# A change to a kernel

A Trainium2 kernel in Tile. Each change is traced through the code before it is run; then its result is given, and at the end why.

## The inputs

From the reference program:

~~~python
D_MODEL = 1024
BATCH = 1
SEQ = 512
DEPTH = 2
GRID_W = 64
CTX_LEN = 256
N_MIXERS = 2
N_ATTN_LAYERS = (DEPTH + N_MIXERS - 1) // N_MIXERS
N_RET_LAYERS = DEPTH // N_MIXERS
HEAD_DIM = 64
N_HEADS = D_MODEL // HEAD_DIM
N_KV_HEADS = N_HEADS // 4
GQA_GROUP = N_HEADS // N_KV_HEADS
WINDOW = 128
ATTN_BLOCK = 128
ATTN_PROJ = (N_HEADS + 2 * N_KV_HEADS) * HEAD_DIM
RET_HEADS = D_MODEL // 256
RET_QK_DIM = D_MODEL // RET_HEADS
RET_V_DIM = 2 * D_MODEL // RET_HEADS
RET_VWIDTH = 2 * D_MODEL
RET_CHUNK = 128
RET_PROJ = 2 * D_MODEL + 2 * RET_VWIDTH
D_FF = -(-8 * D_MODEL // (3 * 256)) * 256
ROPE_BASE = 10000.0
EPS = 1e-6
NEG_INF = -1e30
kernel_name = 'hybrid_swa_sink_retention_dit'
_drawn_inputs = setup_inputs
def setup_inputs(seed: int = 0) -> dict:
    key = jax.random.key(seed)
    ks = jax.random.split(key, 19)
    f32 = jnp.float32
    def nrm(k, shape, scale):
        return jax.random.normal(k, shape, f32) * scale
    gamma = 1.0 - 2.0 ** (-5.0 - np.arange(RET_HEADS))
    decay_init = jnp.asarray(np.log(gamma / (1.0 - gamma)), dtype=f32)
    return {
        'x': nrm(ks[0], (BATCH, SEQ, D_MODEL), 1.0),
        'c': nrm(ks[1], (BATCH, D_MODEL), 1.0),
        'ctx': nrm(ks[2], (BATCH, CTX_LEN, D_MODEL), 1.0),
        'c_ctx': nrm(ks[3], (D_MODEL,), 1.0),
        'ada_w': nrm(ks[4], (DEPTH, D_MODEL, 6 * D_MODEL), 0.5 * D_MODEL ** -0.5),
        'ada_b': nrm(ks[5], (DEPTH, 6 * D_MODEL), 0.02),
        'norm1_g': 1.0 + nrm(ks[6], (DEPTH, D_MODEL), 0.02),
        'norm2_g': 1.0 + nrm(ks[7], (DEPTH, D_MODEL), 0.02),
        'ffn_w_in': nrm(ks[8], (DEPTH, D_MODEL, 2 * D_FF), D_MODEL ** -0.5),
        'ffn_w_out': nrm(ks[9], (DEPTH, D_FF, D_MODEL), D_FF ** -0.5),
        'attn_w_qkv': nrm(ks[10], (N_ATTN_LAYERS, D_MODEL, ATTN_PROJ), D_MODEL ** -0.5),
        'attn_q_norm': 1.0 + nrm(ks[11], (N_ATTN_LAYERS, HEAD_DIM), 0.02),
        'attn_k_norm': 1.0 + nrm(ks[12], (N_ATTN_LAYERS, HEAD_DIM), 0.02),
        'attn_sink': nrm(ks[13], (N_ATTN_LAYERS, N_HEADS), 0.5),
        'attn_w_o': nrm(ks[14], (N_ATTN_LAYERS, N_HEADS * HEAD_DIM, D_MODEL), (N_HEADS * HEAD_DIM) ** -0.5),
        'ret_w_qkvg': nrm(ks[15], (N_RET_LAYERS, D_MODEL, RET_PROJ), D_MODEL ** -0.5),
        'ret_decay_logit': decay_init[None, None, :] + nrm(ks[16], (N_RET_LAYERS, 2, RET_HEADS), 0.01),
        'ret_gn_g': 1.0 + nrm(ks[17], (N_RET_LAYERS, RET_VWIDTH), 0.02),
        'ret_w_o': nrm(ks[18], (N_RET_LAYERS, RET_VWIDTH, D_MODEL), RET_VWIDTH ** -0.5),
    }
def setup_inputs(seed=0):
    import zlib
    import numpy as np
    out = dict(_drawn_inputs(seed))
    spreads = {}
    factors = {'norm1_g': 7.681,
     'norm2_g': 6.412,
     'attn_q_norm': 8.0,
     'attn_k_norm': 8.0,
     'attn_sink': 8.0,
     'ret_gn_g': 8.0}
    for name, (base, spread) in spreads.items():
        noise = np.random.default_rng([zlib.crc32(name.encode()), seed]).standard_normal(out[name].shape)
        drawn = base * np.exp(spread * noise) if base else spread * noise
        out[name] = jnp.asarray(drawn.astype(out[name].dtype))
    for name, factor in factors.items():
        out[name] = (out[name] * factor).astype(out[name].dtype)
    return out
~~~

## The kernel

This version passes the check below. Parts that the changes do not touch are left out, as marked.

~~~python
import math
from contextlib import ExitStack
import concourse.bass as bass
import concourse.tile as tile
from concourse import mybir
from concourse._compat import with_exitstack
F32 = mybir.dt.float32
F32R = mybir.dt.float32r
BF16 = mybir.dt.bfloat16
AF = mybir.ActivationFunctionType
ALU = mybir.AluOpType
P = 128
D = 1024
KT = D // P
SX = 512
SC = 256
# ... lines 17 to 27 left out
HALVES = (slice(0, 256), slice(256, 512))
C_ADAB = 0
# ... lines 30 to 42 left out
def dit_kernel(ctx, tc, xT, cT, crow, small, consts, masks, tabs0, tabs1, jtab, adaQ, adaN, adaT, wst, out):
    nc = tc.nc
    mult, add, sub = ALU.mult, ALU.add, ALU.subtract
    PSUM = bass.MemoryType.PSUM
    NTOK = (SX, SC)
    grid = ctx.enter_context(tc.tile_pool(name="grid", bufs=1, side="right"))
    nc.vector.memset(grid.tile([P, 56], F32, name="off_grid"), 0.0)
    cp = ctx.enter_context(tc.tile_pool(name="cp", bufs=1, reuse_waits="tile"))
    rp = ctx.enter_context(tc.tile_pool(name="rp", bufs=1, reuse_waits="tile"))
    psJ = ctx.enter_context(tc.tile_pool(name="psJ", bufs=1, reuse_waits="tile", space=PSUM))
    def T(pool, cols, tag, bufs, dt=F32):
        return pool.tile([P, cols], dt, tag=tag, bufs=bufs, name=tag)
    def pj(n=512):
        return T(psJ, 512, "pj", 2)[:, :n]
# ... lines 57 to 63 left out
    mods = {(l, s): cp.tile([P, 6, 8], F32, name=f"mod{l}{s}") for l in range(2) for s in range(2)}
# ... lines 65 to 75 left out
    def after(ins, others):
        for o in others:
            tc.add_manual_dep(ins.ins, o.ins.name, order, reason="table set turn")
    def ln_exp_turn():
        pre = nc.scalar.preload_act_table_set("natural_log_exp_and_others")
        after(pre, turn["silu"])
        turn.update(pre=pre, lnexp=[], silu=[])
    def lnexp(*args, **kw):
        ins = nc.scalar.activation(*args, **kw)
        after(ins, [turn["pre"]])
        turn["lnexp"].append(ins)
        return ins
    def silu(out_, in_):
        ins = nc.scalar.activation(out_, in_, AF.Silu)
        after(ins, turn["silu"][:1] or turn["lnexp"])
        turn["silu"].append(ins)
    def fold_gain(l, s, which, d0=0, d1=8):
        g0 = (2 * l + which) * 8
        nc.vector.scalar_tensor_tensor(acol[l, s, which][:, d0:d1], mods[l, s][:, 3 * which + 1, d0:d1], 1.0,
                                       gm2[:, g0 + d0:g0 + d1], add, mult)
    wpos, wsel, ring = [0], [0], []
    def w_raw(pool=None, bufs=2):
        raw = T(pool or rp, 1024, "wraw", bufs)
        nc.sync.dma_start(raw, wst[wpos[0]])
# ... lines 100 to 102 left out
        bufs = own
# ... lines 104 to 109 left out
    def next_w(pool, own=2, raw=None, behind=(), late=()):
        raw = raw or w_raw()
        w = w_parts(pool, own)
        after(split(raw, *w, behind), late)
# ... lines 114 to 129 left out
    def split(t, hi, lo, behind=()):
        after(nc.scalar.copy(hi, t), behind)
        return nc.vector.tensor_tensor(lo, t, hi, op=sub)
    def load_stream(s, engines=(nc.sync, nc.sync)):
# ... lines 134 to 142 left out
        else:
            for k in range(0, KT, 2):
                t = T(rp, 512, "res", 12)
                nc.sync.dma_start(t.rearrange("p (a n) -> p a n", a=2), cT[:, k:k + 2, :])
                res += [t[:, 0:SC], t[:, SC:2 * SC]]
# ... lines 148 to 150 left out
    def t_hn(n):
        return T(rp, 512, "hn", 2)[:, :n]
    def t_y(s):
        return T(rp, NTOK[s], f"y{s}", 1)
    def neg_half_rstd(y, z, tot, count, behind=()):
        after(lnexp(y, tot, AF.Ln, scale=1.0 / count, bias=eps), behind)
        lnexp(y, y, AF.Exp, scale=-0.5)
        ins = nc.scalar.activation(z, y, AF.Square, scale=0.5 / math.sqrt(count))
# ... lines 159 to 162 left out
    def add_square(s, k, t, c=slice(None), eng=nc.vector, tmp=t_sq, fresh=True):
# ... lines 164 to 167 left out
        sq = tmp(NTOK[s])[:, c]
# ... lines 169 to 171 left out
    def rms(s, c=slice(None), bank=pj, behind=()):
# ... lines 173 to 175 left out
        after(nc.tensor.matmul(tot, ones, y, start=True, stop=True), behind)
# ... lines 177 to 182 left out
    def h_tiles(s):
        hi = t_h(s)
        if s == 0:
            return hi, t_h(s)
        return hi[:, 0:SC], hi[:, SC:2 * SC]
    def modulate(l, s, which, k, res, h, c=slice(None), t=None, behind=()):
        y = ssq[s][:, c]
        if t is None:
            t = t_hn(y.shape[1])
        after(nc.vector.scalar_tensor_tensor(t, res[k][:, c], acol[l, s, which][:, k:k + 1], y, mult, mult), behind)
        hi, lo = h[0][:, c], h[1][:, c]
        b = mods[l, s][:, 3 * which, k:k + 1]
        nc.scalar.activation(hi, t, AF.Identity, bias=b)
        return nc.vector.scalar_tensor_tensor(lo, t, b, hi, add, sub)
# ... lines 197 to 202 left out
    def gated_add(s, l, part, d, o, res):
        return nc.vector.scalar_tensor_tensor(res[d], o, mods[l, s][:, part, d:d + 1], res[d], mult, add)
# ... lines 205 to 210 left out
    def ada_tile(l, part, d, streams, cr, behind, room):
# ... lines 212 to 214 left out
        for s in streams:
            junk = T(rp, 1024, "y0", 1, BF16) if l else T(room, 1024, "junk", 1, BF16)
            res.append(nc.vector.tensor_tensor_reduce(junk, w, cr[:, s * 1024:(s + 1) * 1024], 1.0,
                                                      sm_t[:, C_ADAB + l * 48 + j:C_ADAB + l * 48 + j + 1], mult, add,
                                                      mods[l, s][:, part, d:d + 1]))
            after(res[-1], behind)
# ... lines 221 to 235 left out
    after(nc.scalar.preload_act_table_set("silu_and_others"), turn["lnexp"])
    def unit_load(u):
        w = []
        for kk in range(4):
            w.append(T(st_p, 1024, "adan", 8))
            nc.sync.dma_start(w[kk], adaN[u, kk])
        return [t[:, a * 512:(a + 1) * 512] for t in w for a in range(2)]
    def ada_unit(u, w, bank=pT, ccol=ccol):
# ... lines 244 to 251 left out
        def finish():
# ... lines 253 to 255 left out
            for s in range(2):
                nc.vector.tensor_tensor(mods[0, s][:, part, d0:d0 + 4], tv[:, s, :],
# ... lines 258 to 265 left out
    def ada_quarter(q, w, fill):
# ... lines 267 to 281 left out
        bias = sm_t[:, C_ADAB:C_ADAB + 16].rearrange("p (f d) -> p f d", f=2)[:, :, 2 * q:2 * q + 2]
        def columns(s):
            col = mods[0, s][:, 0:2, 2 * q:2 * q + 2]
            nc.vector.tensor_tensor(col, tv[:, s, 0], bias, op=add)
# ... lines 286 to 297 left out
    def load_w(pool, tag, bufs):
        raw.append(T(pool, 1024, tag, bufs))
        nc.sync.dma_start(raw[-1], wst[wpos[0]])
# ... lines 301 to 304 left out
    def split_low():
        i = lows.pop(0)
        nc.vector.tensor_tensor(wkv[i][1], raw[i], wkv[i][0], op=sub)
    lows = [0, 1, 2, 3]
# ... lines 309 to 320 left out
    mtmp = [t_hn(min(4, NM - i) * P) for i in range(0, NM, 4)]
# ... lines 322 to 328 left out
    kvx = [pj(), pj()]
# ... lines 330 to 333 left out
    def squares0(s):
        for k in range(KT):
            add_square(s, k, res0[s][k], tmp=(lambda n: T(st_p, 512, "hs", 3)[:, :n], lambda n: T(st_p, SC, "sc", 2)[:, :n])[s])
# ... lines 337 to 341 left out
    def hidden0(s, *ks, between=()):
        y, ts = ssq[s], []
        for k in ks:
# ... lines 345 to 351 left out
            nc.scalar.activation(h[s][k][0], ts[-1], AF.Identity, bias=mods[0, s][:, 0, k:k + 1])
        for b in between:
            b()
        for k, t in zip(ks, ts):
            nc.vector.scalar_tensor_tensor(h[s][k][1], t, mods[0, s][:, 0, k:k + 1], h[s][k][0], add, sub)
    def keys(s, q):
        for j in range(2):
            o = kvx[j] if s == 0 else kvc[:, j * SC:(j + 1) * SC]
# ... lines 360 to 365 left out
    def values(s, q, tiles=None):
        first = None
        for t in tiles or ((0, 1, 2, 3), (4, 5))[s]:
            tok = slice((t - 4 * s) * P, (t - 4 * s) * P + P)
            o = kvv[t // 2][:, t % 2 * 256:t % 2 * 256 + 256]
            for k in (2 * q, 2 * q + 1):
                cs = slice((k % 4) * 256, (k % 4) * 256 + 256)
                (whi, wlo), (hi, lo) = wkv[2 + q // 2], h[s][k]
                for i, (a, b) in enumerate(((hi, whi), (hi, wlo), (lo, whi))):
# ... lines 375 to 378 left out
    with tc.manual_schedule(engines={mybir.EngineType.PE, mybir.EngineType.DVE, mybir.EngineType.Activation}):
        for n in (SX, SX, SX, SX, 256):
# ... lines 381 to 384 left out
        busy(SX)
# ... lines 386 to 431 left out
    kx, kc = {}, {}
# ... lines 433 to 435 left out
    for a, b, o in zip(kn, ksq, (kvx[0], kvc, kvx[1])):
        nc.scalar.activation(b, o, AF.Square)
        nc.scalar.activation(a, o, AF.Identity, scale=qk_gain[:, 1:2])
# ... lines 439 to 450 left out
    def key_parts(e, src, tag="k", bufs=8):
# ... lines 452 to 456 left out
        nc.vector.tensor_tensor(k1[64:128, :], src, hi_same, op=sub)
        nc.vector.tensor_tensor(k2[0:64, :], src, hi_same, op=sub)
        return k1, k2
    q, stats = {}, {}
    def make_q(j, raw=None):
# ... lines 462 to 464 left out
        else:
            rows = [[T(ap, 656, "pr", PRB, F32R)[:, :512] for _ in range(2)] for _ in range(2)]
            for i, (hi, lo) in enumerate(rows):
                split(raw[:, i * 512:(i + 1) * 512], hi, lo)
# ... lines 469 to 471 left out
        def part(s, k0, k1):
            if k0 == 0:
                o[s] = pj(NTOK[s])
            for k in range(k0, k1):
                mm3(o[s], parts_of(k), h[s][k], k == 0, k == KT - 1)
        def shape(s):
            n = NTOK[s]
            sq, qn = t_sq(n), t_hn(n)
            nc.scalar.activation(qn, o[s], AF.Identity, scale=qk_gain[:, 0:1])
# ... lines 481 to 491 left out
            else:
                qa, qb = qa[:, 0:SC], qa[:, SC:2 * SC]
            nc.scalar.copy(qa[0:64, :], qn[0:64, :])
            nc.scalar.copy(qb[64:128, :], qn[64:128, :])
            nc.vector.tensor_tensor(qa[64:128, :], qn[0:64, :], qa[0:64, :], op=sub)
            nc.vector.tensor_tensor(qb[0:64, :], qn[64:128, :], qb[64:128, :], op=sub)
            q[2 * j, s] = qa
            q[2 * j + 1, s] = qb
        def norms():
            tot = pj(12)
# ... lines 502 to 509 left out
            for e in range(2):
                hd = 2 * j + e
                nc.vector.tensor_scalar(ue[:, e], ue[:, e], nsink[:, hd:hd + 1], -4.0 / HD, op0=mult, op1=mult)
                stats[hd] = qs
# ... lines 514 to 524 left out
    with tc.manual_schedule(engines={mybir.EngineType.PE}):
        after(values(0, 2), [last_key])
# ... lines 527 to 535 left out
        for e in range(2):
            k1, k2 = key_parts(e, kn[1], "kc", 4)
            kc[e], kc[2 + e] = ((k1[:, c], k2[:, c]) for c in HALVES)
# ... lines 539 to 544 left out
    vt = []
    for t in range(6):
        v = T(akv, 256, "v", 6)
        nc.scalar.copy(v, kvv[t // 2][:, t % 2 * 256:t % 2 * 256 + 256])
        vt.append(v)
# ... lines 550 to 555 left out
    class Block:
# ... lines 557 to 562 left out
        def score(self, i):
            g, s, b, n = self.g, self.s, self.b, len(self.keys) * P
            hd, nl = 4 * g + i, len(self.lk) * P
# ... lines 566 to 568 left out
            qt = q[hd, s][:, b * P:(b + 1) * P]
            pt = T(ap, 656, "pr", PRB)[:, :n + 1]
            top = stats[hd][:, 1, c + hd % 2:c + hd % 2 + 1]
            nc.gpsimd.tensor_copy(pt[:, n:n + 1], top)
            lo, x0 = st[:, i % 2:i % 2 + 1], self.lk[0] * P if nl else 0
            if nl == 384:
                runs = [(nl, SC, 5 * P, [(0, SC, kc)]), (0, nl, 2 * P, [(0, nl, kx)])]
            elif nl == 0:
                runs = [(0, SC, 5 * P, [(0, SC, kc)])]
            elif b == 0:
                runs = [(0, n, 3 * P, [(0, nl, kx), (nl, SC, kc)])]
            else:
                runs = [(0, n, 0, [(0, SC, kc), (SC, nl, kx)])]
            for c0, w, m0, parts in runs:
                bank = pS()[:, :w]
                for p0, pw, kk in parts:
                    for r in range(2):
                        keys = kk[g][r] if kk is kc else kk[g][r][:, x0:x0 + pw]
                        nc.tensor.matmul(bank[:, p0:p0 + pw], qt, keys, start=r == 0, stop=r == 1)
                nc.vector.tensor_tensor_reduce(pt[:, c0:c0 + w], bank, mask[:, m0:m0 + w], 1.0, top, add, ALU.min, lo)
                top = lo
# ... lines 590 to 592 left out
            y = stats[hd][:, 0, c:c + 2]
            nc.vector.scalar_tensor_tensor(st[:, 2:4], st[:, 0:2], -1.0, y, mult, mult)
            for e in range(2):
                pt = self.pr[i - 1 + e]
                lnexp(pt, pt, AF.Exp, scale=y[:, e:e + 1], bias=st[:, 2 + e:3 + e], accum_out=st[:, 4 + e:5 + e])
# ... lines 598 to 614 left out
        def output(self):
            g, s, b = self.g, self.s, self.b
            O = pO()[:, :256]
            for ki, (t, tt) in enumerate(zip(self.keys, self.tt)):
                vg = vt[t][:, g * HD:(g + 1) * HD]
# ... lines 620 to 624 left out
            if g == NKV - 1:
# ... lines 626 to 628 left out
                for e in range(2):
                    hi, lo = o_t[s][2 * g + e]
                    cs = slice(b * P, b * P + P)
                    split(O[:, e * P:e * P + P], hi[:, cs], lo[:, cs])
# ... lines 633 to 645 left out
    def splits_o(g, s, bp):
        def head(e):
            def go(behind):
# ... lines 649 to 651 left out
                hi, lo = o_t[s][2 * g + e]
                cs = slice(bp * 256, bp * 256 + 256)
                split(src, hi[:, cs], lo[:, cs], behind)
# ... lines 655 to 667 left out
    after(nc.scalar.activation(t1, dec, AF.Abs), [turn["pre"]])
    lnexp(t1, t1, AF.Exp, scale=-1.0)
# ... lines 670 to 687 left out
    def context_out(d, w):
        o = pj(SC)
# ... lines 690 to 699 left out
    for g in range(NKV):
        final = g == NKV - 1
        for i, (s, b) in enumerate((latent + context, latent + context, mixed, late)[g]):
# ... lines 703 to 706 left out
            if (g, i) >= SPLIT_AT:
                first = len(parts_o) == 18
                for _ in range(PARTS_AT[g, i]):
                    parts_o.pop(0)([copy])
# ... lines 711 to 722 left out
    WIDE = SX + SC
    THIRDS = (slice(0, 384), slice(384, WIDE))
# ... lines 725 to 729 left out
    for d4 in range(0, KT, 4):
# ... lines 731 to 734 left out
        for d in range(d4, d4 + 4):
            o = pj(SX)
# ... lines 737 to 739 left out
            if (0, d) in WO_ADA:
                last_ada = ada_tile(0, *ada_wo.pop(0), (0, 1), cr, [ins], wo_p)
        for d in range(d4, d4 + 4) if d4 else ():
            ins = context_out(d, w[d - d4])
            if d == 4:
                after(last_ada[1], [ins])
# ... lines 746 to 749 left out
    def product(o, a, b, c0, first):
        for k in range(4):
            ws = slice(c0 + k * P, c0 + (k + 1) * P)
            (whi, wlo), (xhi, xlo) = (t[:, ws] for t in b), a(k)
            for i, (p, r) in enumerate(((whi, xhi), (wlo, xhi), (whi, xlo))):
                nc.tensor.matmul(o, p, r, start=first and k + i == 0, stop=k == 3 and i == 2,
                                 skip_group_check=not first)
    def quarter_sums(g, u, behind=()):
        l_, r_ = slice(0, 512), slice(512, 1024)
        after(nc.vector.tensor_tensor(g[:, l_], u[:, l_], g[:, l_], op=sub), behind)
        nc.vector.tensor_tensor(u[:, l_], u[:, r_], u[:, l_], op=sub)
        nc.vector.tensor_tensor(u[:, r_], u[:, r_], g[:, l_], op=sub)
        nc.vector.tensor_tensor(g[:, r_], g[:, r_], u[:, r_], op=sub)
    for s in range(2):
        fold_gain(0, s, 1)
    F = ExitStack()
    psF = F.enter_context(tc.tile_pool(name="psF", bufs=1, reuse_waits="tile", space=PSUM))
    Q = ExitStack()
    hq = Q.enter_context(tc.tile_pool(name="hq", bufs=1, reuse_waits="tile", side="right"))
    fp = F.enter_context(tc.tile_pool(name="fp", bufs=1, reuse_waits="tile"))
    quarter = lambda: T(hq, 768, "aq", 20, F32R)
    parts = lambda t: (t[:, 0:384], t[:, 384:768])
    bank = lambda n: T(psF, 512, n, 2)[:, 0:384]
    fp32 = [T(ep, 2 * WIDE, "act", 5) for _ in range(4)]
    tm = [fp32[k % 4][:, k // 4 * WIDE:(k // 4 + 1) * WIDE] for k in range(KT)]
    A = {(k, 0): parts(T(ep, 768, "aq", 8, F32R)) for k in range(KT)}
    A.update({(k, 1): parts(quarter()) for k in range(KT)})
    def latent_shape():
        h1 = THIRDS[0]
        for k in range(KT):
            t, b, (hi, lo) = tm[k], mods[0, 0][:, 3, k:k + 1], A[k, 0]
            nc.vector.scalar_tensor_tensor(t[:, 0:SX], xr[k], acol[0, 0, 1][:, k:k + 1], ssq[0], mult, mult)
            ins = nc.scalar.activation(hi, t[:, h1], AF.Identity, bias=b)
            end = nc.vector.scalar_tensor_tensor(lo, t[:, h1], b, hi, add, sub)
        return ins, end
    context_shifts = []
# ... lines 786 to 792 stand in the diff
                ins = nc.scalar.activation(t, t, AF.Identity, bias=mods[0, s][:, 3, k:k + 1])
                if s:
                    context_shifts.append(ins)
                else:
                    after(ins, [last_shape])
            split(tm[k][:, THIRDS[1]], *A[k, 1])
    park = T(fp, 2048, "crow", 1)
    def token_sums():
# ... lines 801 to 806 stand in the diff
            nc.vector.tensor_tensor(park[:, k * 384:(k + 1) * 384], t2[:, h1], t1[:, h1], op=sub)
            for n, t in ((1, t2[:, h2]), (3, t1[:, h2]), (2, t1[:, h1])):
                S[n, k] = parts(quarter())
                split(t, *S[n, k])
    def last_sum():
        for k in range(4):
            S[4, k] = parts(quarter())
            split(park[:, k * 384:(k + 1) * 384], *S[4, k])
    S = {}
    operand = {"11": lambda k: A[k, 0], "12": lambda k: A[k + 4, 0], "22": lambda k: A[k + 4, 1],
               **{n: (lambda k, n=n: S[n, k]) for n in (1, 2, 3, 4)}}
    def new_act():
        return T(ep, 2 * WIDE, "act", 5, F32R)
    def finish_half(a, i, t, up):
        nc.vector.tensor_tensor(t, t, up, op=mult)
        c = THIRDS[i]
        return split(t, a[:, c], a[:, c.start + WIDE:c.stop + WIDE])
    def project_half(w, i, tag):
        o = bank(tag)
        project(w, [A[k, i] for k in range(KT)], o)
        return o
    def gate_half(w, i):
        t = t_hn(384)
        silu(t, project_half(w, i, "X"))
        return t
    def plain(w, ts=()):
        a = new_act()
        ts = [*ts, *(gate_half(w[0], i) for i in range(len(ts), 2))]
        for i in range(2):
            finish_half(a, i, ts[i], project_half(w[1], i, "Y"))
        return a
    def first_two(w, w1):
        a, ts = new_act(), []
        for i in range(2):
            X, Y = bank("X"), bank("Y")
# ... lines 842 to 845 left out
            if i == 0:
                for shift in context_shifts:
                    after(shift, turn["silu"][-1:])
# ... lines 849 to 853 left out
    def ada_next(behind):
        if ada_q:
            ada_tile(*ada_q.pop(0), cr, [behind], fp)
    def seven():
        g, u = raw_turn(), raw_turn()
        l_, r_ = slice(0, 512), slice(512, 1024)
        b11 = w_parts(fp, 1)
        split(g, *b11)
        t1 = T(fp, 512, "bhi", 1, F32R), T(fp, 512, "blo", 1, F32R)
        nc.vector.tensor_tensor(g[:, l_], u[:, l_], g[:, l_], op=sub)
        split(g[:, l_], *t1)
        nc.vector.tensor_tensor(g[:, l_], u[:, r_], g[:, l_], op=sub)
        nc.vector.tensor_tensor(g[:, r_], g[:, r_], g[:, l_], op=sub)
        b24 = w_parts(fp, 1)
        half = split(g, *b24)
        nc.vector.tensor_tensor(u[:, l_], u[:, r_], u[:, l_], op=sub)
        b3 = w_parts(fp, 1)
        split(u, *b3)
        if cr:
            ada_next(half)
        X, Y, Z = bank("X"), bank("Y"), bank("Z")
        c11, c12, c22, c21 = t_hn(384), t_hn(384), t_sq(384), t_sq(384)
# ... lines 876 to 894 left out
    streams = ((0, xr, slice(0, SX)), (1, cres, slice(SX, WIDE)))
    ctx_sum = []
    def square_and_stats(s, d, t):
# ... lines 898 to 900 left out
        if d == 1:
            ln_exp_turn()
            rms(0)
            ctx_sum.append(pj(SC))
        for k in ((d - 2,) if 1 < d < KT - 1 else range(KT - 3, KT) if d == KT - 1 else ()):
            sq = t_sq(SC)
            nc.scalar.activation(sq, cres[k], AF.Square)
            nc.tensor.matmul(ctx_sum[0], ones, sq, start=k == 0, stop=k == KT - 1, skip_group_check=True)
    def spare_w(late=()):
        raw, w = w_raw(), (T(fp, 1024, "wraw", 1, F32R), T(fp, 1024, "adaw", 1, F32R))
        after(split(raw, *w), late)
        return w
    def output(acts, final):
# ... lines 914 to 916 left out
        def one(s, res, c, d):
            while len(w) * nd <= d:
                w.append(spare_w() if final and len(w) == 2 else next_w(fp, 1, raw_turn()))
            wd = w[d // nd]
            o = bank("X" if final else "Z")[:, 0:SC] if s else pj()
            for k in range(gsz):
                c0 = k * nd * P + (d % nd) * P
                mm3(o, (wd[0][:, c0:c0 + P], wd[1][:, c0:c0 + P]),
                    (acts[k][:, c], acts[k][:, c.start + WIDE:c.stop + WIDE]), k == 0, k == gsz - 1)
# ... lines 926 to 938 left out
    def unit(u):
# ... lines 940 to 945 left out
        return ada_unit(u, w, pj, columns)
# ... lines 947 to 959 left out
    for gsz in FFN_GROUPS:
        acts = []
        for i in range(gsz):
            if f < PLAIN:
                acts.append(first[f])
                if f == 1:
                    ends.pop(0)()
            else:
# ... lines 968 to 971 left out
                if f == PLAIN:
                    ends.pop(0)()
# ... lines 974 to 976 left out
                    ada_next(end)
            if i == 0 and prev is not None:
                output(prev, False)
            f += 1
        prev = acts
    assert not ada_q
    Q.close()
    H = ExitStack()
    hpool[0] = H.enter_context(tc.tile_pool(name="hR", bufs=1, reuse_waits="tile", side="right"))
    wsel[0] = 0
    output(prev, True)
    F.close()
    E.close()
    for l, s, w in ((1, 0, 0), (1, 1, 0), (1, 0, 1)):
        fold_gain(l, s, w)
    R = ExitStack()
    hS = H.enter_context(tc.tile_pool(name="hS", bufs=1, reuse_waits="tile", side="right"))
    psR = R.enter_context(tc.tile_pool(name="psR", bufs=1, reuse_waits="tile", space=PSUM))
    qw = R.enter_context(tc.tile_pool(name="qw", bufs=1, reuse_waits="tile"))
    qa = R.enter_context(tc.tile_pool(name="qa", bufs=1, reuse_waits="tile"))
    qp = R.enter_context(tc.tile_pool(name="qp", bufs=1, reuse_waits="tile"))
    W4 = lambda n: T(psR, 512, n, 2)
    hpool[1] = qp
    h_sum = [(T(hS, 512, "sA", 16, F32R), T(hS, 512, "sA", 16, F32R)) for _ in range(KT)]
    h_first = [T(hpool[0], 512, "aq", 12, F32R) for _ in range(4)]
    h_rest = [(T(hpool[0], 512, "aq", 12, F32R), T(hpool[0], 512, "aq", 12, F32R)) for _ in range(4)]
    chunk_base = wpos[0]
    def chunk(i, own=False):
        raw = T(qw, 1024, "wx", 4) if own else T(rp, 1024, "wraw", 2)
        nc.sync.dma_start(raw, wst[i])
        return raw
    def split_chunk(raw, behind=()):
# ... lines 1009 to 1015 stand in the diff
        def of(n):
            if isinstance(n, int):
                return lambda k: [a[:, HALVES[n % 2 if n < 3 else n == 3]] for a in sums[2 * k + (n in (2, 3))]]
            return lambda k: first(4 * (n[1] == "2") + k, int(n[0]) - 1)
        return of
    def token_sums(hm, part, sh2, sums, behind=()):
        q1, q2 = HALVES
        shift = mods[1, 0][:, part]
        nc.vector.tensor_tensor(sh2[:, 0:4], shift[:, 0:4], shift[:, 4:8], op=add)
        for k in range(4):
            t1, t2 = hm[k], hm[k + 4]
            after(nc.vector.scalar_tensor_tensor(t2[:, q2], t1[:, q2], sh2[:, k:k + 1], t2[:, q2], add, add), behind)
            nc.vector.tensor_tensor(t1[:, q2], t1[:, q1], t1[:, q2], op=sub)
            nc.vector.scalar_tensor_tensor(t1[:, q1], t2[:, q2], shift[:, k:k + 1], t1[:, q1], sub, sub)
            mid = split(t1, *sums[2 * k + 1])
            nc.vector.scalar_tensor_tensor(t2[:, q1], t2[:, q1], shift[:, k + 4:k + 5], t1[:, q1], add, sub)
            other_sums.append((t2, *sums[2 * k]))
        return mid
    def other_parts():
        while other_sums:
            split(*other_sums.pop(0))
    def first_quarters(k, half):
        if k < 4:
            return h_first[k][:, 0:SC], h_first[k][:, SC:2 * SC]
        return [a[:, HALVES[half]] for a in h_rest[k - 4]]
    quarter_of = operands(first_quarters, h_sum)
    def latent_norm(ks, behind=()):
        b, y = mods[1, 0], ssq[0]
        for k in ks:
            hm.append(t_qk(F32))
            t = hm[k]
            after(nc.vector.scalar_tensor_tensor(t, xr[k], acol[1, 0, 0][:, k:k + 1], y, mult, mult), behind)
            c = HALVES[0] if k < 4 else slice(0, SX)
            hi, lo = first_quarters(k, 0) if k < 4 else h_rest[k - 4]
            nc.scalar.activation(hi, t[:, c], AF.Identity, bias=b[:, 0, k:k + 1])
            nc.vector.scalar_tensor_tensor(lo, t[:, c], b[:, 0, k:k + 1], hi, add, sub)
    h_ctx = []
    def context_norm(behind):
        ssq[1] = t_y(1)
        neg_half_rstd(ssq[1], t_sq(SC), ctx_sum[0], D, behind)
        h, last = norm_mod(1, 1, 0, cres)
        h_ctx.extend(h)
        return last
    def context_half(i):
        return lambda k: h_ctx[4 * i + k]
    def product_q(o, a, w, first):
        for k in range(4):
            xhi, xlo = a(k)
            for e in range(2):
                ws = slice(k * 256 + e * P, k * 256 + e * P + P)
                for i, (p, r) in enumerate(((w[0], xhi), (w[1], xhi), (w[0], xlo))):
                    ins = nc.tensor.matmul(o[:, e * SC:(e + 1) * SC], p[:, ws], r, start=first and k + e + i == 0,
                                           stop=k == 3 and i == 2, skip_group_check=True)
        return ins
    def product_v(os, a, w, first, tiles=(0, 1), by_k=False):
        for t, k in ((t, k) for k in range(4) for t in tiles) if by_k else ((t, k) for t in tiles for k in range(4)):
            tok = slice(t * P, t * P + P)
            whi, wlo = (p[:, k % 2 * 512:k % 2 * 512 + 512] for p in w[k // 2])
            xhi, xlo = (x[:, tok] for x in a(k))
            for i, (p, r) in enumerate(((xhi, whi), (xhi, wlo), (xlo, whi))):
# ... lines 1076 to 1090 stand in the diff
        jt = T(qp, 1152, "rj", 1)
        nc.sync.dma_start(jt, jtab)
        lf, lb = lg[:, hd:hd + 1], lg[:, 4 + hd:5 + hd]
        nlb = dcol[:, 3, hd:hd + 1]
        dx, dcx, dt_ = T(qa, 896, "dx", 1), T(qa, 640, "dcx", 1), t_hn(256)
        after(lnexp(dx[:, 512:896], jt[:, 128:512], AF.Exp, scale=lf), behind)
        lnexp(dx[:, 0:384], jt[:, 0:384], AF.Exp, scale=nlb, bias=dcol[:, 2, hd:hd + 1])
        lnexp(dt_[:, 0:128], jt[:, 640:768], AF.Exp, scale=lf)
        lnexp(dt_[:, 128:256], jt[:, 768:896], AF.Exp, scale=lb)
        nc.vector.tensor_tensor(dt_, dt_, jt[:, 896:1152], op=mult)
        nc.vector.tensor_tensor(dx[:, 384:512], dt_[:, 0:128], dt_[:, 128:256], op=add)
# ... lines 1102 to 1108 stand in the diff
            strip_sums.extend(sums)
        return dx, dcx
    strip_sums = []
    def rope_tables():
        t = T(qp, 1152, "rj", 1)[:, 0:1024]
        nc.sync.dma_start(t.rearrange("p (a n) -> p a n", a=2), tabs1)
        return t[:, 0:512], t[:, 512:1024]
    def first_weights_v(hd):
        return [split_chunk(chunk(chunk_base + 16 * hd + 4 + i)) for i in range(2)]
    def values_first(w, by_k=False):
        Y = [W4("Z"), W4("Z")]
        ins = product_v(Y, quarter_of("11"), w, True, by_k=by_k)
        vt = [T(rp, 512, "res", 12) for _ in range(4)]
        for t in range(2):
            nc.scalar.copy(vt[t], Y[t])
        return w, Y, vt, ins
    def context_values(w):
        c = [pj(), pj()]
        product_v(c, context_half(0), w, True)
        return c
    latent_norm(range(2))
    wsel[0] = 2
    b11 = first_weights_v(0)
    latent_norm(range(2, KT), [last_split[0]])
    b11, Yv, vt, ins = values_first(b11, True)
    normed = context_norm([ins])
    for hd in range(RH):
        bq = chunk_base + 16 * hd
        bv, bg = bq + 4, bq + 8
        def other_values():
            b21 = [split_chunk(chunk(bv + i)) for i in (2, 3)]
            Xv = [W4("X"), W4("X")]
            product_v(Xv, quarter_of("12"), b21, True)
            for t in range(2):
                nc.vector.tensor_tensor(vt[t], vt[t], Xv[t], op=add)
            c = cv if hd else context_values(b11)
            product_v(c, context_half(1), b21, False)
            vt.extend((T(rp, 512, "y0", 1), T(qp, 512, "vc", 1)))
            for t in range(2):
                nc.scalar.copy(vt[4 + t], c[t])
        if hd == 0:
            other_values()
        r11, r21 = chunk(bq), chunk(bq + 1)
        k11, k21 = split_chunk(r11), split_chunk(r21)
        if hd == 0:
            sums = token_sums(hm, 0, T(qp, 64, "sh2", 1), h_sum, [normed])
            dx, dcx = strips(0, [sums])
        cos1, sin1 = rope_tables()
        Y, X, kc = W4("Y"), W4("X"), W4("X")
        kt, qt = [[T(qa, 512, "gate", 4) for _ in range(2)] for _ in range(2)]
        halves = lambda o: enumerate((o[:, 0:SC], o[:, SC:2 * SC]))
        product_q(Y, quarter_of("11"), k11, True)
        for e, o in halves(Y):
            nc.scalar.copy(kt[e][:, HALVES[0]], o)
        product_q(X, quarter_of("12"), k21, True)
        later = [nc.vector.tensor_tensor(kt[e][:, HALVES[0]], kt[e][:, HALVES[0]], o, op=add)
                 for e, o in halves(X)]
# ... lines 1166 to 1175 stand in the diff
        w2 = split_chunk(r11, () if hd else [sums])
        other_parts()
        nc.vector.tensor_tensor(r21, r21, r11, op=sub)
        nc.vector.tensor_tensor(r11, q22, r11, op=sub)
        w1 = split_chunk(r11)
        first = [] if hd else [last_split[0]]
# ... lines 1182 to 1189 stand in the diff
            nc.scalar.copy(qt[e][:, HALVES[0]], o)
        product_q(Y2, quarter_of(1), w1, True)
        for e, o in halves(Y2):
            nc.scalar.copy(qt[e][:, HALVES[1]], o)
        product_q(Y, quarter_of(3), w3, False)
        for e, o in halves(Y):
            nc.vector.tensor_tensor(qt[e][:, HALVES[1]], qt[e][:, HALVES[1]], o, op=add)
        product_q(Y2, quarter_of(4), w22, False)
        for e, o in halves(Y2):
            nc.vector.tensor_tensor(qt[e][:, HALVES[0]], qt[e][:, HALVES[0]], o, op=add)
# ... lines 1200 to 1207 stand in the diff
        for i in range(2):
            g12.append(chunk(bg + i, True))
            g22 = chunk(bg + 2 + i, True)
            v11.append(chunk(bv + i))
# ... lines 1212 to 1223 stand in the diff
            nc.scalar.copy(gate[t], Yv[t])
# ... lines 1225 to 1241 stand in the diff
                khi, klo = kk[i]
                qhi, qlo = qh[i]
                nc.tensor.matmul(so, khi[:, tok], qhi, start=i == 0, stop=False)
                nc.tensor.matmul(so, khi[:, tok], qlo, start=False, stop=False)
                nc.tensor.matmul(so, klo[:, tok], qhi, start=False, stop=i == 1)
            sd = t_hn(SX)
            dec_ap = dx[:, 384 - 128 * mm:896 - 128 * mm] if s == 0 else dcx[:, 128 - 128 * mm:640 - 128 * mm]
            nc.vector.scalar_tensor_tensor(sd, so, 1.0 / 16.0, dec_ap, mult, mult)
            ss = T(qw, 1024, "wx", 4, F32R)
            split(sd, ss[:, 0:512], ss[:, 512:])
            return (v[:, 0:512], v[:, 512:]), (ss[:, 0:512], ss[:, 512:])
        def accumulate(m, v, sc):
            for n in range(4):
                ns = slice(n * P, n * P + P)
                nc.tensor.matmul(ov[n], sc[0][:, ns], v[0], start=m == 0, stop=False)
# ... lines 1257 to 1262 stand in the diff
            accumulate(m - 1, *pend)
            pend = cur
        accumulate(5, *pend)
# ... lines 1266 to 1272 stand in the diff
        last = hd == RH - 1
        product_v(Zg, quarter_of(1), w1, True)
        for t in range(2):
            nc.vector.tensor_tensor(gate[2 + t], gate[2 + t], Zg[t], op=add)
        product_v(Zg, quarter_of(4), w22, False, (0,))
        if hd:
            ln_exp_turn()
        small_t = T(rp, 256, "y1", 1)
        mv = small_t[:, 0:64]
        mean, var = mv[:, 0:8:2], mv[:, 1:8:2]
        r, z = mv[:, 8:12], mv[:, 12:16]
        for n in range(4):
            bst = small_t[:, 64 + 16 * n:70 + 16 * n]
            nc.vector.bn_stats(bst, ov[n])
            nc.vector.bn_aggr(mv[:, 2 * n:2 * n + 2], bst)
        lnexp(r, var, AF.Ln, bias=eps)
        lnexp(r, r, AF.Exp, scale=-0.5)
        nc.vector.tensor_tensor(z, r, r, op=mult)
        nc.vector.scalar_tensor_tensor(z, var, EPS, z, add, mult)
        nc.vector.tensor_scalar(z, z, -0.5, 1.5, op0=mult, op1=add)
        nc.vector.tensor_tensor(r, r, z, op=mult)
        for n in (2, 3, 0, 1):
            nc.vector.tensor_scalar(ov[n], ov[n], mv[:, 2 * n:2 * n + 1], r[:, n:n + 1], op0=sub, op1=mult)
        if not last:
            dx, dcx = strips(hd + 1)
        def gated(n):
            silu(gate[n], gate[n])
            nc.vector.tensor_tensor(gate[n], ov[n], gate[n], op=mult)
        tps, turns = [], []
        yt = [(t_qk(), t_qk()) for _ in range(4)]
        def transposes(i):
            if not tps:
# ... lines 1305 to 1308 left out
        def turned(c):
            for e, (hi, lo) in enumerate(yt):
                gn = sm_t[:, C_GN + hd * 4 + e:C_GN + hd * 4 + e + 1]
                turns.append(nc.scalar.activation(hi[:, c], tps[e][:, c], AF.Identity, scale=gn))
                nc.vector.scalar_tensor_tensor(lo[:, c], tps[e][:, c], gn, hi[:, c], mult, sub)
# ... lines 1314 to 1322 left out
        if not last:
            b11, Yv, vt, ins = values_first(first_weights_v(hd + 1))
            transposes(1)
            transposes(0)
            turned(slice(0, SX))
            cv = context_values(b11)
        wpos[0] = chunk_base + 16 * hd + 12
        w = []
        def out_tile(d, c, tags="XY"):
            while len(w) * 2 <= d:
                w.append(next_w(hpool[0]))
            oo = (W4(tags[d % 2]) if tags[d % 2] != "j" else pj())[:, c]
# ... lines 1335 to 1339 left out
            return nc.vector.scalar_tensor_tensor(xr[d][:, c], oo, mods[1, 0][:, 2, d:d + 1], xr[d][:, c], mult, add)
        if hd < RH - 1:
            for d in range(KT):
                out_tile(d, slice(0, SX))
            continue
        for i in range(4):
            if i < 2:
                raw = w_raw()
                w.append([[T(qp, 512, "hc", 8, F32R) for _ in range(2)] for _ in range(2)])
                for j in range(2):
                    split(raw[:, j * 512:(j + 1) * 512], w[i][0][j], w[i][1][j])
            else:
                w.append((T(rp, 1024, "whi", 2, F32R), T(rp, 1024, "wlo", 2, F32R)))
                split(w_raw(), *w[i], turns[3:4])
        H.close()
        hM, hW, hX = (ctx.enter_context(tc.tile_pool(name=n, bufs=1, reuse_waits="tile", side="right"))
                      for n in ("hM", "hW", "hX"))
        ahead = []
        def first_weights(room, behind=()):
            raw = w_raw()
            hi, lo = room()
            ahead.append((hi, lo))
            after(nc.scalar.copy(hi, raw), behind)
            nc.vector.tensor_tensor(lo, raw, hi, op=sub)
        wx_parts = lambda: (T(qw, 1024, "wx", 4, F32R), T(qw, 1024, "wx", 4, F32R))
        hW_parts = lambda: (T(hW, 1024, "whi", 2, F32R), T(hW, 1024, "wlo", 2, F32R))
        hm = [T(hM, 512, "hm", 8) for _ in range(KT)]
# ... lines 1367 to 1370 left out
        def second_norm(k, c, behind=()):
            return modulate(1, 0, 1, k, xr, hx[k], c, hm[k][:, c], behind)
        ln_exp_turn()
        for i, c in ((0, HALVES[1]), (1, HALVES[0])):
            for d in range(KT):
# ... lines 1376 to 1386 left out
                if i == 1 and d > 3:
                    after(ins, done[d - 4:d - 3])
# ... lines 1389 to 1392 left out
    def second_half(behind):
        norm_end.append(rms(0, HALVES[0], behind=behind))
# ... lines 1395 to 1411 left out
    def finish(go, uo):
        act, t = new_act(), t_hn(SX)
        silu(t, go)
        first_mult.append(nc.vector.tensor_tensor(t, t, uo, op=mult))
        first_end.append(split(t, *act))
# ... lines 1417 to 1430 left out
    def seven():
        g, u = w_raw(fp, 2), w_raw()
        b11 = w_parts(fp, 4)
        b22 = T(hM, 512, "hm", 8, F32R), T(hM, 512, "hm", 8, F32R)
        b14, b32 = w_parts(fp, 4), w_parts(fp, 4)
        split(g, *b11, norm_end)
        split(u[:, 512:1024], *b22, norm_end)
        quarter_sums(g, u, first_end[1:2])
        split(u, *b32, first_adds)
        split(g, *b14, first_adds)
        X, Y, Z = (T(psF, 512, n, 2)[:, 0:SC] for n in "XYZ")
        t, up = t_hn(SX), t_sq(SX)
# ... lines 1443 to 1462 left out
        split(t, *act)
        return act
    def output(acts, final):
# ... lines 1466 to 1468 left out
        for d in range(KT):
            while len(w) * nd <= d:
                w.append(next_w(fp, 4))
            wd = w[d // nd]
            o = pj()
# ... lines 1474 to 1477 left out
            if len(first_adds) < 2:
                first_adds.append(ins)
                after(first_mult[2], [ins])
# ... lines 1481 to 1484 left out
    for gsz in FFN_GROUPS:
        acts = []
        for i in range(gsz):
            if f < 2:
                acts.append(first[f])
            elif f == 2:
                w = [next_w(fp, behind=norm_end) for _ in range(2)]
                token_sums(hm, 3, sh2, sA)
# ... lines 1493 to 1504 left out
def _weight_stream(np, qkv, wo0, ffn_in, ffn_out, qkvg, wo1):
# ... lines 1506 to 1519 left out
    def ffn(w_in, w_out):
        def output(f0, gsz):
            nd = 1024 // (gsz * P)
            rows = w_out[f0 * P:(f0 + gsz) * P].reshape(gsz, P, D).transpose(1, 0, 2)
            for i in range(D // (nd * P)):
                ch.append(rows[:, :, i * nd * P:(i + 1) * nd * P].reshape(P, 1024))
        f0, prev = 0, None
        for gsz in FFN_GROUPS:
            for f in range(f0, f0 + gsz):
                ch.append(_cols(w_in, 128 * f, 128))
                ch.append(_cols(w_in, DFF + 128 * f, 128))
                if f == f0 and prev is not None:
                    output(*prev)
            prev = (f0, gsz)
            f0 += gsz
# ... lines 1535 to 1537 left out
    for hd in range(RH):
        k = qkvg[:, 1024 + 256 * hd:1280 + 256 * hd][:, perm].reshape(2, 4, P, 256).transpose(0, 2, 1, 3)
        q = qkvg[:, 256 * hd:256 * hd + 256][:, perm].reshape(2, 4, P, 256).transpose(0, 2, 1, 3)
        ch += [k[0].reshape(P, 1024), k[1].reshape(P, 1024), q[0].reshape(P, 1024), q[1].reshape(P, 1024)]
        for base in (2048, 4096):
            v = qkvg[:, base + 512 * hd:base + 512 * hd + 512].reshape(4, 2, P, 512).transpose(0, 2, 1, 3)
            ch += [v[i].reshape(P, 1024) for i in range(4)]
        rows = wo1[512 * hd:512 * hd + 512].reshape(4, P, D).transpose(1, 0, 2)
# ... lines 1546 to 1549 left out
def _angles(np, head_dim):
    ax = head_dim // 2
    inv = (np.float32(10000.0) ** (-np.arange(0, ax, 2, dtype=np.float32) / np.float32(ax))).astype(np.float32)
    pos = np.arange(SX)
# ... lines 1554 to 1582 left out
def _layout(np, x, c, ctx, c_ctx, ada_w, ada_b, norm1_g, norm2_g, ffn_w_in, ffn_w_out, attn_w_qkv,
            attn_q_norm, attn_k_norm, attn_sink, attn_w_o, ret_w_qkvg, ret_decay_logit, ret_gn_g, ret_w_o):
    f = np.float32
    xT = np.ascontiguousarray(x[0].T.reshape(KT, P, SX).transpose(1, 0, 2))
    cT = np.ascontiguousarray(ctx[0].T.reshape(KT, P, SC).transpose(1, 0, 2))
# ... lines 1588 to 1605 left out
    wst = _weight_stream(np, attn_w_qkv[0], attn_w_o[0], ffn_w_in, ffn_w_out, ret_w_qkvg[0], ret_w_o[0])
    return dict(xT=xT, cT=cT, crow=crow, small=small, consts=consts, masks=masks, tabs0=tabs0, tabs1=tabs1,
                jtab=jtab, adaQ=adaQ, adaN=adaN, adaT=adaT, wst=wst)
def kernel(**inputs):
# ... lines 1610 to 1619 left out
    args.append(nc.dram_tensor("out_0_dram", (P, KT, SX), F32, kind="ExternalOutput").ap())
# ... lines 1621 to 1624 left out
    return np.ascontiguousarray(y.transpose(1, 0, 2).reshape(D, SX).T)[None]
~~~

## The check

Each version is built for the chip and then run in the instruction-level simulator with its race detector on. The run must end, and the outputs must be finite and agree with the reference within bounds. A version can fail by a data race, a semaphore race, a deadlock, NaN or inf, wrong values, a read of memory that it has not written, or a refusal by the build. The simulator fills memory that was never written with NaN and refuses most reads of bytes that still belong to an earlier tile. Tile gives a tile its slot at its first write; tiles of one tag take their slots in the order in which the code first writes them, while other ready work may be reordered; a deadlock over slots is found when the kernel is built.

## Change 1, to the kernel above

~~~diff
--- before.py
+++ after.py
@@ -786,7 +786,7 @@
     def context_shape(behind):
         rms(1, behind=behind)
         for k in range(KT):
-            for s, c in ((0, slice(0, SX)), (1, slice(SX, WIDE))):
+            for s, c in ((0, slice(384, SX)), (1, slice(SX, WIDE))):
                 t = tm[k][:, c]
                 if s:
                     nc.vector.scalar_tensor_tensor(t, cres[k], acol[0, 1, 1][:, k:k + 1], ssq[1], mult, mult)
@@ -801,6 +801,8 @@
         h1, h2 = THIRDS
         for k in range(4):
             t1, t2 = tm[k], tm[k + 4]
+            for j in (k, k + 4):
+                nc.scalar.activation(tm[j][:, h1], tm[j][:, h1], AF.Identity, bias=mods[0, 0][:, 3, j:j + 1])
             nc.vector.tensor_tensor(t2[:, h2], t1[:, h2], t2[:, h2], op=add)
             nc.vector.tensor_tensor(t1[:, h2], t1[:, h1], t1[:, h2], op=sub)
             nc.vector.tensor_tensor(t1[:, h1], t2[:, h2], t1[:, h1], op=sub)
@@ -1009,7 +1011,7 @@
         w = w_parts(hpool[0])
         last_split[0] = split(raw, *w, behind)
         return w
-    last_split, hm, other_sums = [None], [], []
+    last_split, rope_end, rope_sum, hm, other_sums = [None], [None], [None], [], []
     def t_qk(dt=F32R):
         return T(hpool[0], 512, "qk", 8, dt)
     def operands(first, sums):
@@ -1076,15 +1078,15 @@
                 ins = nc.tensor.matmul(os[t], p, r, start=first and k + i == 0, stop=k == 3 and i == 2,
                                        skip_group_check=by_k or not first)
         return ins
-    def rope_pair(o, cos1, sin1):
+    def rope_pair(o, cos1, sin1, behind=()):
         res = []
         for op, f0, f1 in ((sub, cos1, sin1), (add, sin1, cos1)):
             a, b = t_hn(SX), t_sq(SX)
-            nc.vector.tensor_tensor(a, o[0], f0, op=mult)
-            nc.vector.tensor_tensor(b, o[1], f1, op=mult)
-            nc.vector.tensor_tensor(a, a, b, op=op)
+            after(nc.vector.tensor_tensor(a, o[0], f0, op=mult), behind)
+            after(nc.vector.tensor_tensor(b, o[1], f1, op=mult), behind)
+            rope_sum[0] = nc.vector.tensor_tensor(a, a, b, op=op)
             hi, lo = t_qk(), t_qk()
-            split(a, hi, lo)
+            rope_end[0] = split(a, hi, lo)
             res.append((hi, lo))
         return res
     def strips(hd, behind=()):
@@ -1102,7 +1104,7 @@
         lnexp(dcx, jt[:, 0:640], AF.Exp, scale=lf, bias=dcol[:, 0, hd:hd + 1])
         sums = []
         for c in (slice(0, 320), slice(320, 640)):
-            e = t_hn(320)
+            e = t_hn(320) if hd else pj(320)
             lnexp(e, jt[:, c], AF.Exp, scale=nlb, bias=dcol[:, 1, hd:hd + 1])
             sums.append(nc.vector.tensor_tensor(dcx[:, c], dcx[:, c], e, op=add))
         if hd == 0:
@@ -1166,10 +1168,13 @@
         product_q(kc, context_half(0), k11, True)
         product_q(kc, context_half(1), k21, False)
         kch = []
-        for e, o in halves(kc):
-            kk = T(qp, 512, "rkc", 2, F32R)
-            later.append(split(o, kk[:, 0:SC], kk[:, SC:]))
-            kch.append((kk[:, 0:SC], kk[:, SC:]))
+        def context_keys():
+            for e, o in halves(kc):
+                kk = T(qp, 512, "rkc", 2, F32R)
+                after(split(o, kk[:, 0:SC], kk[:, SC:]), [] if hd else rope_end)
+                kch.append((kk[:, 0:SC], kk[:, SC:]))
+        if hd:
+            context_keys()
         q12, q22 = chunk(bq + 2, True), chunk(bq + 3, True)
         nc.vector.tensor_tensor(q12, q22, q12, op=sub)
         nc.vector.tensor_tensor(r11, q12, r11, op=add)
@@ -1182,8 +1187,6 @@
         for ins in later:
             after(ins, first)
         w3, w22, w4 = (split_chunk(r, first) for r in (q12, q22, r21))
-        while strip_sums:
-            after(strip_sums.pop(), [last_split[0]])
         Y2 = W4("Y")
         product_q(Y, quarter_of(2), w2, False)
         for e, o in halves(Y):
@@ -1200,8 +1203,8 @@
         product_q(Y, quarter_of("22"), w4, False)
         for e, o in halves(Y):
             nc.scalar.copy(kt[e][:, HALVES[1]], o)
-        qh = rope_pair(qt, cos1, sin1)
         if hd:
+            qh = rope_pair(qt, cos1, sin1)
             other_values()
         g12, w2, w4 = [], [], []
         v11 = []
@@ -1212,12 +1215,28 @@
             nc.vector.tensor_tensor(g12[i], g22, g12[i], op=sub)
             nc.vector.tensor_tensor(v11[i], g12[i], v11[i], op=add)
             w2.append(split_chunk(v11[i]))
-        w3 = [split_chunk(g) for g in g12]
-        for i in range(2):
-            v21 = chunk(bv + 2 + i, True)
-            nc.vector.tensor_tensor(v21, v21, v11[i], op=sub)
-            w4.append(split_chunk(v21))
+        if hd:
+            w3 = [split_chunk(g) for g in g12]
+            for i in range(2):
+                v21 = chunk(bv + 2 + i, True)
+                nc.vector.tensor_tensor(v21, v21, v11[i], op=sub)
+                w4.append(split_chunk(v21))
+        else:
+            ready, w3, lows = last_split[:], [], []
+            for g in g12:
+                w3.append(split_chunk(g))
+                lows += last_split
+            for i in range(2):
+                nc.scalar.activation(v11[i], v11[i], AF.Identity, scale=-1.0)
+                nc.gpsimd.dma_start(v11[i], wst[bv + 2 + i], accum_op=add)
+            qh = rope_pair(qt, cos1, sin1, ready)
+            for low in lows:
+                after(low, rope_sum)
         kh = rope_pair(kt, cos1, sin1)
+        while strip_sums:
+            after(strip_sums.pop(), rope_sum)
+        if hd == 0:
+            context_keys()
         gate = [T(qa, 512, "gate", 4) for _ in range(4)]
         product_v(Yv, quarter_of(2), w2, False)
         for t in range(2):
@@ -1225,17 +1244,20 @@
         product_v(Yv, quarter_of(3), w3, False)
         for t in range(2):
             nc.scalar.copy(gate[2 + t], Yv[t])
+        if hd == 0:
+            w4 = [split_chunk(v, rope_end) for v in v11]
         def last_values(t):
             product_v(Yv, quarter_of("22"), w4, False, (t,))
             nc.scalar.copy(vt[2 + t], Yv[t])
-        last_values(0)
+        if hd:
+            last_values(0)
         ov = [W4("X"), W4("X"), W4("Y"), W4("Y")]
         def scores(m):
             s = 0 if m < 4 else 1
             mm = m - 4 * s
             tok = slice(mm * P, mm * P + P)
             v = T(qw, 1024, "wx", 4, F32R)
-            split(vt[m], v[:, 0:512], v[:, 512:])
+            after(split(vt[m], v[:, 0:512], v[:, 512:]), [] if hd else rope_end)
             so = pj()
             kk = kh if s == 0 else kch
             for i in range(2):
@@ -1257,6 +1279,8 @@
                 nc.tensor.matmul(ov[n], sc[0][:, ns], v[1], start=False, stop=False)
                 nc.tensor.matmul(ov[n], sc[1][:, ns], v[0], start=False, stop=m == 5)
         pend = scores(0)
+        if hd == 0:
+            last_values(0)
         last_values(1)
         for m in range(1, 6):
             cur = scores(m)
@@ -1266,7 +1290,7 @@
         w1 = []
         for i in range(2):
             g, v = chunk(bg + i), chunk(bv + i)
-            nc.vector.tensor_tensor(g, g, v, op=sub)
+            after(nc.vector.tensor_tensor(g, g, v, op=sub), [] if hd else rope_end)
             w1.append(split_chunk(g))
         w22 = [split_chunk(chunk(bg + 2 + i)) for i in range(2)]
         Zg = [W4("Z"), W4("Z")]
~~~

### Trace

1. Inventory in diff order.
 - context_shape: the latent shift of `tm[k]` now covers columns 384:512 instead of 0:512.
 - Layer-0 token_sums: two ACT shifts per k on `tm[k]` and `tm[k+4]`, columns 0:384.
 - New lists `rope_end`, `rope_sum`. rope_pair records its last sum and last split, and takes `behind`.
 - strips: for hd 0, `e` moves from tag "hn" to PSUM tag "pj".
 - The `kc` split (tag "rkc") becomes context_keys, deferred for hd 0.
 - The strip-sum edges move to after the k rope.
 - For hd 0 the q rope moves behind the value-weight splits.
 - For hd 0 the `w4` source becomes the negated `v11` plus an accumulating GpSimd DMA.
 - For hd 0 `w4` is split later and last_values(0) follows scores(0).
 - scores and the `w1` subtraction gain `rope_end` edges.

2. Does every latent column get its shift exactly once? latent_shape writes 0:512 unshifted and makes `A[k,0]` from `t[:, h1]` with bias `b` added on both parts. context_shape shifts 384:512 and the context shifts 512:768, then `split(tm[k][:, THIRDS[1]], *A[k, 1])` reads 384:768, all shifted. In token_sums at k=0, j is 0 and 4; at k=3, j is 3 and 7. All eight tiles get 0:384 shifted before `t1[:, h1]` is read, and before `park` reads `t2[:, h1]`. The bias column is `mods[0, 0][:, 3, j]`, the same part and tile index. No printed line between reads h1 as shifted. Values agree.

3. Can the new ACT writes overtake latent_shape's reads? They are in place on tracked tiles, so the write-after-read against `hi` and `lo` is a tile dependency. They depend on no context shift and no silu, so the edge `after(shift, turn["silu"][-1:])` gains no return path. Identity is already used beside Silu.

4. PSUM `e`: pj(320) is 1280 bytes of a 2 KiB bank, fp32. ACT may write it, and `dcx + e` has one PSUM input on DVE, as the Trainium skill's PSUM page allows. Two tiles fill both "pj" slots until the strip sums run. Earlier pj tiles are the two context_values banks, freed by `nc.scalar.copy(vt[4 + t], c[t])`, which precede strips in the code. The next pj in head 0 is `so` in scores(0). Everything printed between uses W4 tags.

5. Could those sums wait on something that waits on them? They now follow `rope_sum` of the k rope. The rope needs the table DMA, whose "rj" slot needs the readers of `jt` finished: the exponentials and the `dt_` multiply. The exponentials do not need the sums: those into `e` take pj slots. The rope's `a` takes "hn" slots, and `dt_` is freed by the ungated dx add. The chain ends in `so` and in `dcx` at m=4, both later. Acyclic.

6. `kc` sits in one of two "X" banks. Between its products and context_keys no W4("X") is made: Y2 is "Y", Yv is "Z". `ov` takes two X banks afterwards, first written in accumulate(0), after context_keys in code. The split edge points to `rope_end`, which does not need `ov`. `kch` is a list filled before scores(4) reads it. For hd above 0 the function runs in place; its splits no longer enter `later`, but `first` is empty there. The change is inert there.

7. Are the lists ever used while holding None? In head 0 qh sets both before `after(low, rope_sum)`, and kh sets them again before the strip edges, context_keys, `w4`, scores and `w1`. `ready = last_split[:]` copies the low split of `w2[1]`. `lows += last_split` takes the current entry each trip, two in all.

8. Low splits of `w3` behind the q-rope sum: the rope needs `qt`, which comes from q-weight products already issued, and hn/sq tiles. It needs no value weight. The g12 tiles stay in "wx": four slots hold g12[0], g22, g12[1], g22, and the next wx writer is scores(0), after the rope. The "gate" tag has four slots, kt two and qt two. gate[0] and gate[1] wait for a rope's reads, and neither rope waits for the value products. The rope destinations need "qk" slots, eight for qh plus kh, freed by the token-sum and other_parts splits issued before. No loop appears.

9. `w4` arithmetic: `v11` holds v11+g22-g12 after the add, and its w2 split reads it. The ACT Identity with scale -1.0 negates exactly. `nc.gpsimd.dma_start(v11[i], wst[bv + 2 + i], accum_op=add)` then gives v21 - v11 for i=0 and i=1, the old value. Engine: accumulate needs SWDGE, which GpSimd is. The Sync load of the same stream into the same tiles shows no cast, and the destination is SBUF.

10. Does the accumulate read early or get read early? The Trainium skill's DMA page warns that an accumulate beside another access of the same bytes loses writes. The other accesses are the load, DVE add, w2 splits and negation, all before it on the tracked tile. The `w4` copy and subtraction read after it. Tile draws the semaphores between each pair, and the two transfers hit different tiles. Each destination element is named once.

11. "wraw" has two slots, both held by `v11` until the `w4` splits. The next wraw chunks are in the w1 loop, later in code. w_parts calls keep the order w2, w3, w4, w1. The choice of slots inside w_parts is left out, but only PE uses of w2 and w3, which need no w4, free them.

12. Value tiles: scores(0) reads `vt[0]`, complete already. last_values(0) and (1) write `vt[2]` and `vt[3]` before scores(2) and scores(3). For hd 0 the two gate copies read Yv before the "22" product adds to it. Accumulation order in Yv is still 2, 3, 22.

13. No fault was found. The riskiest access is the accumulating DMA into `v11`, closed by Tile's dependencies on that tile and by its GpSimd issue. Second is the pair of held pj banks, closed by the absence of any pj before scores(0). Residual doubt lies in hidden pool sizes and the builder's handling of `accum_op`. The forecast is a pass.

Verdict before the run: it passes the check (chance of passing: 82 in 100).

### Result

The version passed the check.

## Why change 1 passed

A near version deadlocked:

~~~text
DeadlockException: Deadlock detected!
Tile rj_10390 (needed by I-10391, InstDMACopy from kernel.py::1094) is waiting for a slot of tag 'rj' (without tag= or offset=, a tile's tag is its name) of pool 'qp' (bufs=1); all of that tag's slots are held by rj_9691.
Tile wraw_10301 (needed by I-10302, InstDMACopy from kernel.py::1008) is waiting for a slot of tag 'wraw' (without tag= or offset=, a tile's tag is its name) of pool 'rp' (bufs=2); all of that tag's slots are held by wraw_9971, wraw_9983.
[cut]
~~~

From that version to this one:

~~~diff
--- before.py
+++ after.py
@@ -1105,5 +1105,5 @@
         sums = []
         for c in (slice(0, 320), slice(320, 640)):
-            e = t_hn(320)
+            e = t_hn(320) if hd else pj(320)
             lnexp(e, jt[:, c], AF.Exp, scale=nlb, bias=dcol[:, 1, hd:hd + 1])
             sums.append(nc.vector.tensor_tensor(dcx[:, c], dcx[:, c], e, op=add))
@@ -1235,5 +1235,5 @@
         kh = rope_pair(kt, cos1, sin1)
         while strip_sums:
-            after(strip_sums.pop(), rope_end)
+            after(strip_sums.pop(), rope_sum)
         if hd == 0:
             context_keys()
~~~

The weak place is the head-0 scratch of `strips`. Each `e` is held until its `dcx` sum has run, and those sums now wait for the k rope. Both ropes take `a` from `t_hn`, tag "hn", which has two slots. `e = t_hn(320) if hd else pj(320)` puts the two head-0 tiles in PSUM instead. Both "pj" slots stay held, but the next `pj()` is `so` in `scores(0)`, later in the code.

In the near version the two `e` tiles fill "hn". The sums wait for `rope_end` of the k rope, and the ropes wait for an "hn" slot: a cycle. The printed part of the message, which is cut, names only its fallout. The `rj` load is the one in `strips` for the next head. It likely waits on head 0's rope tables, which the ropes never finished reading. The two held `wraw` tiles are likely `v11`, whose `w4` splits wait for `rope_end`.

The second differing line, `rope_sum` for `rope_end`, would not open the cycle alone, since the k rope's last sum needs "hn" too (not run). Before the change the sums waited only on a weight split, which takes no "hn" tile. The rule, a slot stays held until its readers run, comes from the message and the code.

On a chip. No chip run of this version is shown, and a pass in the simulator leaves that open.

The trace in hindsight. Steps 4 and 5 decided it: they place `e` in "pj", free `dt_` by an ungated add, and find no pj writer before `so`. They never say that two `e` tiles left in "hn" would starve the rope, which is what the near run shows, so the tag change is checked but its purpose is not stated. Step 13 ranks the accumulating DMA first and the held banks second; the near run points to the second. One sentence of step 8 is false: it says the q rope needs no value weight, but `qh = rope_pair(qt, cos1, sin1, ready)` puts the rope's multiplies behind the low split of `w2[1]`, which is made from `v11[1]`. No loop follows, since that split comes before the `w3` low splits that wait for the rope. Step 11 rests on the left-out lines of `w_parts`, and step 13 leaves doubt over pool sizes and `accum_op`; the pass settles both for the builder and simulator only.

To carry over. When a change delays the readers of scratch tiles behind a later computation, count the slots of their tag and check that this computation, and everything before it, never needs more tiles of that tag at once than the held ones leave free.
